# A change to a kernel

A Trainium2 kernel in raw Bass. Each change is traced through the code before it is run; then its result is given, and at the end why.

## The inputs

From the reference program:

~~~python
D_MODEL = 1024
BATCH = 1
SEQ = 256
DEPTH = 2
CHUNK = 128
EPS = 1e-6
A_GROUPS = 4
A_GROUP_DIM = 128
A_WIDTH = A_GROUPS * A_GROUP_DIM
B_HEADS = 4
B_KEY_DIM = 64
B_VAL_DIM = 128
B_QK_WIDTH = B_HEADS * B_KEY_DIM
B_V_WIDTH = B_HEADS * B_VAL_DIM
B_GATE_RANK = 16
B_GATE_NORMALIZER = 16.0
EVEN_SPLITS = (A_WIDTH, A_WIDTH, B_QK_WIDTH, B_QK_WIDTH, B_GATE_RANK, B_V_WIDTH, B_V_WIDTH)
EVEN_IN = sum(EVEN_SPLITS)
EVEN_MIX_WIDTH = A_WIDTH + B_V_WIDTH
C_HEADS = 16
C_HEAD_DIM = 64
C_WIDTH = C_HEADS * C_HEAD_DIM
ODD_SPLITS = (C_WIDTH, C_WIDTH, C_WIDTH, C_WIDTH, C_HEADS)
ODD_IN = sum(ODD_SPLITS)
D_FF_DENSE = 2816
N_EXPERTS = 8
TOP_K = 2
D_FF_EXPERT = 3584
N_EVEN = (DEPTH + 1) // 2
N_ODD = DEPTH // 2
GRID_W = 64
CTX_LEN = 256
ROPE_THETA = 10000.0
Q_BLOCK = 128
MLA_HEADS = 4
MLA_Q_RANK = 256
MLA_KV_RANK = 128
MLA_NOPE = 64
MLA_ROPE = 32
MLA_V = 64
DIFF_HEADS = 4
DIFF_QK = 32
DIFF_V = 2 * DIFF_QK
GQA_HEADS = 8
GQA_KV_HEADS = 2
GQA_DIM = 64
def setup_inputs(seed=0):
    out = dict(first_inputs(seed))
    for name, value in second_inputs(seed + 1).items():
        if name != "x":
            out[name + "_2"] = value
    return out
def setup_inputs(seed=0):
    import zlib
    import numpy as np
    out = dict(_drawn_inputs(seed))
    spreads = {}
    factors = {'even_ln_b': 3.379,
     'odd_q_g': 4.427,
     'odd_k_g': 4.613,
     'g_attn_pre_2': 2.837,
     'g_mla_q_2': 8.0,
     'g_mla_kv_2': 6.627,
     'lambda_q2_2': 4.157,
     'lambda_k2_2': 7.056,
     'g_diff_sub_2': 12.034,
     'g_gqa_q_2': 8.0,
     'g_gqa_k_2': 8.0,
     'g_ffn_post_2': 2.896,
     'lambda_q1_2': 4.005,
     'lambda_k1_2': 8.0}
    for name, (base, spread) in spreads.items():
        noise = np.random.default_rng([zlib.crc32(name.encode()), seed]).standard_normal(out[name].shape)
        drawn = base * np.exp(spread * noise) if base else spread * noise
        out[name] = __import__('jax').numpy.asarray(drawn.astype(out[name].dtype))
    for name, factor in factors.items():
        out[name] = (out[name] * factor).astype(out[name].dtype)
    return out
~~~

## The kernel

This version passes the check below. Parts that the changes do not touch are left out, as marked.

~~~python
from contextlib import ExitStack
import numpy as np
import concourse.bass as bass
from concourse import mybir
ALU = mybir.AluOpType
ACT = mybir.ActivationFunctionType
AX = mybir.AxisListType
F32 = mybir.dt.float32
F32R = mybir.dt.float32r
U32 = mybir.dt.uint32
I32 = mybir.dt.int32
P = 128
D = 1024
KT = D // P
T = 256
# ... lines 16 to 21 left out
C_HEADS = 16
# ... lines 23 to 28 left out
GRID_W = 64
# ... lines 30 to 36 left out
N_EVEN_IN, N_ODD_IN, N_IN, N_IN_KV, N_ADA = 21, 33, 17, 9, 48
# ... lines 38 to 63 left out
TOTAL = sum(n for _, n in stream_order())
# ... lines 65 to 86 left out
class Seen:
    def __init__(self):
        self.count = {}
    def next(self, sem, n=1):
        self.count[sem.name] = self.count.get(sem.name, 0) + n
        return self.count[sem.name]
    def now(self, sem):
        return self.count.get(sem.name, 0)
def build(nc, w_packs, vecs, mats, x_t, ctx_t, w_s_t, b_s_row, ln_g_row, ln_b_row, gate_up, out_t):
    with ExitStack() as stack:
        def sb(name, shape, dt=F32):
            return stack.enter_context(nc.sbuf_tensor(name, shape, dt))
        made = {}
        def ev(name):
            if name not in made:
                made[name] = stack.enter_context(nc.semaphore(name))
            return made[name]
        raw = sb("raw", [P, RING, PACK])
        w_hi = sb("w_hi", [P, RING, PACK], F32R)
        w_lo = sb("w_lo", [P, RING, PACK], F32R)
        lat = sb("lat", [P, KT, T])
        con = sb("con", [P, KT, T])
        h_hi = sb("h_hi", [P, KT, T], F32R)
        h_lo = sb("h_lo", [P, KT, T], F32R)
        tmp = sb("tmp", [P, KT, T])
# ... lines 112 to 118 stand in the diff
        logit, sg, prod = (logit_sg[:, n * 2 * T:(n + 1) * 2 * T].rearrange("p (a t) -> p a t", t=T) for n in range(3))
        f_hi = sb("f_hi", [P, 2, T], F32R)
        f_lo = sb("f_lo", [P, 2, T], F32R)
        mod = sb("mod", [P, 2, N_ADA, 2])
        gains = sb("gains", [P, 2, 4, KT, 2])
        small = sb("small", [P, 64])
# ... lines 125 to 131 left out
        def V(name, j=None):
            a, n = VEC[name]
            return vec[:, a:a + n] if j is None else vec[:, a + j:a + j + 1]
        def M(name):
            a, n = MAT[name]
            return mat[:, a:a + n]
# ... lines 138 to 177 left out
        OC = part(T)
        ONC = part(T)
        OF = part(T)
# ... lines 181 to 191 left out
        SLOT_GATE = small[:, 52:53]
# ... lines 193 to 201 left out
        ZR = part(8, T)
        KPE = part(T)
        psum = [stack.enter_context(nc.psum_tensor(f"bank{b}", [P, 512], F32)) for b in range(8)]
        def half(b, j):
            return psum[b][:, j * T:(j + 1) * T]
# ... lines 207 to 218 left out
        hi_done, lo_done, pack_used = ev("hi_done"), ev("lo_done"), ev("pack_used")
# ... lines 220 to 265 left out
        def _(sp):
# ... lines 267 to 273 left out
            for first, count in stream_order():
                done = 0
                while done < count:
# ... lines 277 to 287 left out
                    if n == RING:
                        sp.dma_start(mat[:], mats).then_inc(ev("mat_in"), 16)
                        sp.dma_start(lat[:].rearrange("p k t -> p (k t)"), x_t).then_inc(ev("lat_in"), 16)
# ... lines 291 to 298 left out
            sp.dma_start(out_t, lat[:].rearrange("p k t -> p (k t)")).then_inc(ev("stored"), 16)
            sp.wait_ge(ev("stored"), 16)
        @block.tensor
        def _(pe):
            seen = Seen()
            pos = [0]
            lin = [0]
            wide = [0]
            def mm3(out, a_hi, a_lo, first, last, w_slot, cols, swap=False, check=False):
                hi, lo = w_hi[:, w_slot, cols], w_lo[:, w_slot, cols]
                for n, (x, y) in enumerate(((hi, a_hi), (hi, a_lo), (lo, a_hi))):
                    if swap:
                        x, y = y, x
                    ins = pe.matmul(out, x, y, start=first and n == 0, stop=last and n == 2, skip_group_check=check)
                return ins
            def linear():
                s = pos[0] % RING
                pe.wait_ge(lo_done, pos[0] + 1)
                if lin[0] >= 2:
# ... lines 318 to 323 stand in the diff
                lin[0] += 1
            def linear_tokens(bank, width=512):
                for q in range(4):
# ... lines 327 to 334 left out
                    ins.then_inc(pack_used, 1)
                    pos[0] += 1
                wide[0] += 2
            def lin_all_read():
# ... lines 339 to 350 stand in the diff
                def up(s, par, p):
                    if not isinstance(s, int) or up_base + s >= 2:
                        pe.wait_ge(ev("act_ready"), up_base + s - 1)
                    for w in range(2):
# ... lines 355 to 360 stand in the diff
                def down(s, par, p, first=False, last=False):
                    pe.wait_ge(lo_done, p + 1)
                    pe.wait_ge(ev("act_ready"), up_base + s + 1)
                    slot = (base + par[1]) % RING
# ... lines 365 to 370 stand in the diff
                down(0, (0, 4), base + 4, first=True)
                assert (steps - 2) % 2 == 0
# ... lines 373 to 379 left out
            def attention(kind):
# ... lines 381 to 383 left out
                pe.wait_ge(ev("qk_ready"), seen.next(ev("qk_ready")))
                def scores(u):
                    i, c = units[u]
                    hd, n = heads[i], n_keys(c) * P
                    if u >= 4:
                        pe.wait_ge(ev("exp_done"), seen.now(ev("exp_done")) + u - 3)
# ... lines 390 to 399 left out
                def turn(u):
                    i, c = units[u]
                    pe.wait_ge(ev("prob_ready"), seen.now(ev("prob_ready")) + u + 1)
                    if u >= 2:
                        pe.wait_ge(ev("prob_t_ready"), seen.now(ev("prob_t_ready")) + u - 1)
# ... lines 405 to 407 left out
                def values(i):
                    hd = heads[i]
                    bank, row, w = hd["out"]
                    pe.wait_ge(ev("prob_t_ready"), seen.now(ev("prob_t_ready")) + 2 * i + 2)
                    pair = sum(h["last"] for h in heads[:i])
# ... lines 413 to 555 left out
            pe.wait_ge(ev("cond_ready"), seen.next(ev("cond_ready")))
            def ada(g, j, p):
                if not isinstance(g, int) or g >= 3:
                    pe.wait_ge(ev("ada_row"), g - 2)
                for q in range(4):
# ... lines 561 to 565 left out
                    ins.then_inc(pack_used, 1)
            def ada_turn(g, j):
                pe.wait_ge(ev("ada_row"), g + 1)
                for q in range(4):
                    col = bass.ds(g * 8 + 2 * q, 2)
# ... lines 571 to 581 left out
                    ada_turn(i * 3 + (j - 1), (j - 1) % 3)
            ada_turn(ADA_GROUPS - 1, 2)
            pos[0] = 2 * N_ADA
# ... lines 585 to 591 stand in the diff
                linear_tokens(bank)
            for _ in range(8):
                linear()
# ... lines 595 to 633 left out
                        ins = pe.matmul(o, ST[r:r + 64, h // 2, :], QI[r:r + 64, h // 2, :], start=False, stop=True)
            ins.then_inc(ev("gla_out"), 1)
            pe.wait_ge(ev("squares"), seen.next(ev("squares")))
# ... lines 637 to 651 stand in the diff
                linear_tokens(bank)
            for _ in range(8):
                linear()
            lin_all_read()
            for _ in range(2):
                pe.wait_ge(ev("squares"), seen.next(ev("squares")))
                for k in range(8):
# ... lines 659 to 669 stand in the diff
            for t in range(2):
                ins = pe.transpose(psum[7][:, t * 8:t * 8 + 8], RLT[0:N_EXP, t * P:(t + 1) * P], M("ident")[0:N_EXP, 0:N_EXP])
            ins.then_inc(ev("logits_turned"), 1)
            pe.wait_ge(ev("chosen"), 1)
            pe.matmul(psum[7][:, 0:N_EXP], M("mask01"), SEL[:, 0, :], start=True, stop=True)
            pe.matmul(psum[7][:, 8:8 + N_EXP], M("ones"), SEL[:, 0, :], start=True, stop=False)
# ... lines 676 to 681 left out
            with pe.If(n > P):
                dense_experts(pos[0])
            with pe.Else():
# ... lines 685 to 697 stand in the diff
                            linear()
                    pe.wait_ge(ev("squares"), seen.next(ev("squares")))
                    pe.wait_ge(ev("wide_read"), wide[0])
                    pe.matmul(half(0, 0), M("ones"), sq[:, 0, :], start=True, stop=True)
                    ins = pe.matmul(half(1, 0), M("block64"), sq[:, 1, :], start=True, stop=True)
# ... lines 703 to 707 left out
                    ins.then_inc(ev("sum_ready"), 1)
                    pe.wait_ge(ev("latent_split"), seen.next(ev("latent_split")))
# ... lines 710 to 721 left out
                    ins.then_inc(pack_used, 1)
                    pos[0] += 1
                    if not only_kv:
# ... lines 725 to 730 left out
                        ins.then_inc(pack_used, 1)
                        pos[0] += 1
                    if stream == "latents":
                        pe.wait_ge(ev("rope_in"), seen.next(ev("rope_in")))
                        for n, (rot, _, _, rows, x) in enumerate(ROPED):
                            if n >= 2:
                                pe.wait_ge(ev("rope_out"), seen.now(ev("rope_out")) + n - 1)
                            width = x.shape[1] * T
                            pe.matmul(psum[4 + n % 2][0:rows, 0:width], M(rot)[0:rows, 0:rows], x, start=True, stop=True)\
                              .then_inc(ev("rotated"), 1)
                        seen.next(ev("rope_out"), len(ROPED))
                    if only_kv:
                        continue
# ... lines 744 to 758 stand in the diff
            seen = Seen()
            steps = [0]
            nsplit = [0]
            nlin = [0]
            def A(out, in_, func, **kw):
                return act.activation(out, in_, func, **kw)
            def step(ins):
                steps[0] += 1
                ins.then_inc(ev("act_step"), 1)
            def settle():
                act.wait_ge(ev("act_step"), steps[0])
            def wait(name, n=1):
                act.wait_ge(ev(name), seen.next(ev(name), n))
            def split_at(p, slot, turn, reuse):
                act.wait_ge(raw_in[slot], 16 * turn + 16)
                if reuse:
                    act.wait_ge(pack_used, p - RING + 1)
                    act.wait_ge(lo_done, p - RING + 1)
                A(w_hi[:, slot, :], raw[:, slot, :], ACT.Copy).then_inc(hi_done, 1)
# ... lines 778 to 782 left out
            def lin_wait():
                split_to(2 * N_ADA + nlin_pos[0] + AHEAD)
                nlin_pos[0] += 1
                act.wait_ge(pack_used, 2 * N_ADA + nlin_pos[0])
                b = 4 + nlin[0] % 2
                nlin[0] += 1
                return b
# ... lines 790 to 795 stand in the diff
            def tokens_wide(bank, outs, func=ACT.Copy):
                for _ in range(4):
                    split_to(2 * N_ADA + nlin_pos[0] + AHEAD)
                    nlin_pos[0] += 1
                act.wait_ge(pack_used, 2 * N_ADA + nlin_pos[0])
# ... lines 801 to 803 left out
                    ins.then_inc(ev("wide_read"), 1)
                nwide[0] += 2
            def rsqrt_of(out, in_, scale, bias, sem):
# ... lines 807 to 817 stand in the diff
                        A(h_hi[:, k, :], tmp[:, k, :], ACT.Identity, bias=shift(k)).then_inc(ev("h_hi_ready"), 1)
            def split_tmp():
                for k in range(KT):
                    wait("scaled")
                    A(h_hi[:, k, :], tmp[:, k, :], ACT.Copy).then_inc(ev("h_hi_ready"), 1)
            def skip_linears(n):
                for _ in range(n):
                    split_to(2 * N_ADA + nlin_pos[0] + AHEAD)
                    nlin_pos[0] += 1
                    nlin[0] += 1
            def ffn(n_steps):
# ... lines 829 to 832 left out
                def one(s, par, off, it):
                    act.wait_ge(pack_used, first + 2 if isinstance(s, int) and s == 0 else s * 3 + (first + 1))
                    if not isinstance(s, int) or base + s >= 2:
                        act.wait_ge(ev("act_ready"), base + s - 1)
                    A(sg[:, par, :], half(4 + par, 0), ACT.Silu).then_inc(ev("silu_done"), 1)
# ... lines 838 to 844 left out
                last = p0 + 3 * n_steps >= TOTAL
# ... lines 846 to 876 left out
            def experts(sparse):
# ... lines 878 to 911 left out
                with act.Fori(0, N_EXP) as e:
# ... lines 913 to 921 left out
                    if sparse:
                        act.wait_ge(ev("m_choice_turned"), e + 1)
                        A(choice_t[:], half(7, 0), ACT.Copy)
                        A(SLOT_GATE, psum[7][:, T:T + 1], ACT.Copy).then_inc(ev("m_choice_t"), 1)
# ... lines 926 to 936 left out
                    if sparse:
                        act.wait_ge(pack_used, e * EXP_PACKS + (base + EXP_PACKS))
                        act.wait_ge(ev("m_choice_t"), e + 2)
                        for c in range(2):
                            ins = A(Y_HI[:, 4 * c:4 * c + 4, :], psum[2 + c][:, :].rearrange("p (k s) -> p k s", s=P), ACT.Copy,
                                    scale=SLOT_GATE)
                        ins.then_inc(ev("m_y_hi"), 1)
            act.wait_ge(ev("vec_in"), 16)
            A(cond_s[:].rearrange("p k s -> p (k s)"), V("cond"), ACT.Silu).then_inc(ev("cond_silu"), 1)
            split_to(RING)
            def ada_row(g, j):
                act.wait_ge(pack_used, g * 4 + 4)
                if not isinstance(g, int) or g >= 3:
                    act.wait_ge(ev("ada_turned"), g - 2)
                A(ada_rows[0:2, j, :], psum[4 + j][0:2, :], ACT.Copy).then_inc(ev("ada_row"), 1)
# ... lines 952 to 959 left out
                    ada_row(i * 3 + (3 + j), j)
            nsplit[0] = 2 * N_ADA + AHEAD
# ... lines 962 to 968 stand in the diff
            for t in range(2):
                fm(KTT[:, t, :])
# ... lines 971 to 977 left out
            for t in range(2):
                A(GX[:, t, :], half(6, t), ACT.Identity, bias=V("gate_bias", t)).then_inc(ev("gx_ready"), 1)
# ... lines 980 to 982 left out
            A(QQ, QQ, ACT.Ln, bias=V("one")).then_inc(ev("softplus_ready"), 1)
# ... lines 984 to 986 left out
            A(small[:, 16:18], small[:, 16:18], ACT.Exp, scale=-0.5).then_inc(ev("rstd_ready"), 1)
            wait("diffs_ready")
            A(EK, EK, ACT.Exp, scale=-1.0 / 16).then_inc(ev("exps_ready"), 1)
            A(QQ, QQ, ACT.Exp, scale=1.0 / 16).then_inc(ev("exps_ready"), 1)
            A(QI, G[:, :, P:2 * P], ACT.Exp, scale=1.0 / 16).then_inc(ev("exps_ready"), 1)
            A(KD, KD, ACT.Exp, scale=-1.0 / 16).then_inc(ev("exps_ready"), 1)
            wait("gla_out")
            for b in range(2):
                ins = A(sq[:, b:4:2, :], psum[4 + b][:, :].rearrange("p (a t) -> p a t", a=2), ACT.Square)
                if b == 1:
                    ins.then_inc(ev("squares"), 1)
            for b in range(2):
                step(A(tmp[:, b:4:2, :], psum[4 + b][:, :].rearrange("p (a t) -> p a t", a=2), ACT.Copy))
            settle()
            wait("sum_ready")
            for b in range(2):
                step(A(sq[:, 4 + 2 * b:6 + 2 * b, :], psum[b][:, :].rearrange("p (a t) -> p a t", a=2), ACT.Ln,
                       scale=1.0 / P, bias=V("eps")))
            settle()
# ... lines 1006 to 1016 stand in the diff
            for t in range(8):
                fm(OK[:, t, :])
# ... lines 1019 to 1022 left out
            act.wait_ge(ev("lin_read"), nlin[0])
            A(OF[0:C_HEADS], OF[0:C_HEADS], ACT.Identity, bias=V("forget_bias")[0:C_HEADS]).then_inc(ev("f_ready"), 1)
# ... lines 1025 to 1027 left out
            A(ONC[0:C_HEADS], ONC[0:C_HEADS], ACT.Ln, bias=V("one")[0:C_HEADS]).then_inc(ev("softplus_ready"), 1)
            for which, x in enumerate((OQ, OK)):
                if which:
                    wait("qk_scaled")
                A(sq[:], x, ACT.Square).then_inc(ev("squares"), 1)
                wait("sum_ready")
                for b in range(4):
                    step(A(sq[:, 2 * b:2 * b + 2, :], psum[b][:, :].rearrange("p (a t) -> p a t", a=2), ACT.Ln,
                           scale=1.0 if which == 0 else 1.0 / 64, bias=V("eps64") if which == 0 else V("eps")))
                settle()
                A(sq[:], sq[:], ACT.Exp, scale=-0.5).then_inc(ev("rs_ready"), 1)
# ... lines 1039 to 1046 stand in the diff
            wait("top_diff")
            A(small[:, 24:26], small[:, 24:26], ACT.Exp).then_inc(ev("top_exp"), 1)
            split_to(2 * N_ADA + nlin_pos[0] + AHEAD)
# ... lines 1050 to 1052 left out
                experts(sparse=False)
            with act.Else():
                experts(sparse=True)
# ... lines 1056 to 1062 stand in the diff
                    k0 = T if stream == "context" else 0
                    col = 1 - s
# ... lines 1065 to 1071 stand in the diff
                        fm(KD2[:, t, k0:k0 + T])
                    fm(ZR[:, 1, :])
                    rows = slice(k0 // P, k0 // P + 2)
# ... lines 1075 to 1082 left out
                    act.wait_ge(ev("lin_read"), nlin[0])
                    act.wait_ge(ev("wide_read"), nwide[0])
                    n = 2 if only_kv else 8
                    A(sq[:, 0:n, :], ZR[:, 0:n, :], ACT.Square).then_inc(ev("squares"), 1)
                    wait("sum_ready")
# ... lines 1088 to 1096 left out
                    A(sq[:, 0:n, :], sq[:, 0:n, :], ACT.Exp, scale=-0.5).then_inc(ev("rs_ready"), 1)
                    wait("latents_normed")
                    n = 1 if only_kv else 3
                    A(h_hi[:, 0:n, :], tmp[:, 0:n, :], ACT.Copy).then_inc(ev("latents_hi"), 1)
                    split_to(2 * N_ADA + nlin_pos[0] + AHEAD)
                    nlin_pos[0] += 1
                    act.wait_ge(pack_used, 2 * N_ADA + nlin_pos[0])
# ... lines 1104 to 1108 left out
                    if not only_kv:
                        split_to(2 * N_ADA + nlin_pos[0] + AHEAD)
                        nlin_pos[0] += 1
                        act.wait_ge(pack_used, 2 * N_ADA + nlin_pos[0])
                        for b in range(2):
                            A(QM[0:MLA_QK, 2 * b:2 * b + 2, :], psum[2 + b][0:MLA_QK, :].rearrange("p (a t) -> p a t", a=2),
                              ACT.Copy, scale=MLA_SCALE).then_inc(ev("qm_ready"), 1)
# ... lines 1116 to 1120 left out
                    A(sq[:, 0:2, :], tmp[:, 2:4, :], ACT.Square).then_inc(ev("squares"), 1)
                    wait("sum_ready")
                    step(A(sq[:, 2:4, :], psum[0][:, :].rearrange("p (a t) -> p a t", a=2), ACT.Ln, scale=1.0 / 64, bias=V("eps")))
                    settle()
# ... lines 1125 to 1142 stand in the diff
            steps = [0]
            nsplit = [0]
# ... lines 1145 to 1150 stand in the diff
            def settle():
                v.wait_ge(ev("dve_step"), steps[0])
            def link(ins):
                step(ins)
                settle()
            def wait(name, n=1):
                v.wait_ge(ev(name), seen.next(ev(name), n))
            def split_at(p, slot, reuse):
                v.wait_ge(hi_done, p + 1)
                if reuse:
                    v.wait_ge(pack_used, p - RING + 1)
                v.tensor_tensor(w_lo[:, slot, :], raw[:, slot, :], w_hi[:, slot, :].bitcast(F32), ALU.subtract)\
                    .then_inc(lo_done, 1)
            def split_to(p):
                while nsplit[0] < min(p, TOTAL):
# ... lines 1166 to 1187 stand in the diff
                    .then_inc(ev("h_ready"), 1)
            def others_read(n, tokens=0):
                for _ in range(n):
                    split_to(2 * N_ADA + npos[0] + AHEAD)
                    npos[0] += 1
                nlin[0] += n - tokens
                nwide[0] += tokens // 2
            def add_linears(x):
                for m in range(KT):
                    split_to(2 * N_ADA + npos[0] + AHEAD)
                    npos[0] += 1
                    v.wait_ge(pack_used, 2 * N_ADA + npos[0])
# ... lines 1200 to 1207 stand in the diff
                split_to(2 * N_ADA + npos[0] + AHEAD)
                p0 = nsplit[0]
                def one(s, par, off, it):
                    v.wait_ge(ev("silu_done"), base + s + 1)
                    if not isinstance(s, int) or base + s >= 2:
                        v.wait_ge(pack_used, s * 3 + (start - 1))
                    v.tensor_tensor(prod[:, par, :], sg[:, par, :], half(4 + par, 1), ALU.mult).then_inc(ev("prod_done"), 1)
# ... lines 1215 to 1224 left out
                last = p0 + 3 * n_steps >= TOTAL
# ... lines 1226 to 1236 left out
            def experts(sparse):
# ... lines 1238 to 1245 left out
                def product(g, p):
                    v.wait_ge(ev("m_silu"), g + 1)
                    v.wait_ge(pack_used, p)
# ... lines 1249 to 1283 left out
                def add(n):
                    v.wait_ge(ev("m_scattered"), n + 1)
                    for b in range(4):
                        ins = v.tensor_tensor(lat[:, 2 * b:2 * b + 2, :], lat[:, 2 * b:2 * b + 2, :],
                                              psum[SCATTER_BANKS[b]][:, :].rearrange("p (a t) -> p a t", a=2), ALU.add)
                    ins.then_inc(ev("m_added"), 1)
# ... lines 1290 to 1344 left out
                if sparse:
# ... lines 1346 to 1352 left out
                    zero = V("zero")
# ... lines 1354 to 1382 left out
            def attention(kind, pair_done):
                heads, n_keys = heads_and_keys(kind)
                pair = 0
# ... lines 1386 to 1493 left out
            v.tensor_tensor(VN, VN, LNB.unsqueeze(1).to_broadcast([P, 2, A_W]), ALU.add).then_inc(ev("vn_ready"), 1)
# ... lines 1495 to 1503 left out
            v.sem_inc(ev("decays_ready"), 1)
# ... lines 1505 to 1522 left out
            wait("rs_ready")
# ... lines 1524 to 1527 left out
            for k in range(KT):
                src = U[:, k, :] if k < 4 else OG[:, k - 4, :]
                v.tensor_copy(tmp[:, k, :], src).then_inc(ev("scaled"), 1)
            for k in range(KT):
                low_part(k)
# ... lines 1533 to 1552 stand in the diff
            wait("rs_ready")
            v.scalar_tensor_tensor(OK, OK, V("odd_k_g"), sq[:], ALU.mult, ALU.mult).then_inc(ev("qk_ready"), 1)
            def odd_pair(hd):
                t = hd["tile"]
                v.tensor_tensor(tmp[:, t, :], half(hd["out"][0], 0), OO[:, t, :], ALU.mult).then_inc(ev("pair_read"), 1)
            attention("odd", odd_pair)
            v.wait_ge(ev("pair_read"), seen.next(ev("pair_read"), 8))
            def hand_on():
                for k in range(KT):
                    v.sem_inc(ev("scaled"), 1)
# ... lines 1563 to 1590 left out
            v.sem_inc(ev("chosen"), 1)
# ... lines 1592 to 1597 left out
            v.sem_inc(ev("routed"), 1)
# ... lines 1599 to 1601 left out
                experts(sparse=False)
            with v.Else():
                experts(sparse=True)
# ... lines 1605 to 1611 stand in the diff
                    only_kv = l == 1 and stream == "context"
                    k0 = T if stream == "context" else 0
                    col = 1 - s
                    norm(x, lambda k: gains[:, l, 0, k, col:col + 1], lambda k: mod[:, l, k, col:col + 1])
                    others_read(N_IN_KV if only_kv else N_IN, 4)
                    wait("rs_ready")
# ... lines 1618 to 1623 left out
                    v.sem_inc(ev("latents_normed"), 1)
# ... lines 1625 to 1637 left out
                    if stream == "latents":
                        v.sem_inc(ev("rope_in"), 1)
                        for n, (_, cos, sin, rows, z) in enumerate(ROPED):
# ... lines 1641 to 1646 left out
                            v.wait_ge(ev("rope_out"), seen.next(ev("rope_out")))
# ... lines 1648 to 1651 left out
                    if only_kv:
                        v.sem_inc(ev("context_keys_ready"), 1)
                        continue
                    v.sem_inc(ev("qk_ready"), 1)
                    def pair(hd):
                        t, b = hd["tile"], hd["out"][0]
                        if hd["kind"] == "diff":
                            link(v.tensor_scalar(sq[:, 4 + t, :], half(b, 1), neg_lam[:, l:l + 1], None, ALU.mult))
                            v.tensor_tensor(tmp[:, t, :], half(b, 0), sq[:, 4 + t, :], ALU.add).then_inc(ev("pair_read"), 1)
                        else:
                            v.tensor_copy(tmp[:, t, :], half(b, 0)).then_inc(ev("pair_read"), 1)
                    attention(stream, pair)
                    v.wait_ge(ev("pair_read"), seen.next(ev("pair_read"), 8))
                    v.sem_inc(ev("diff_ready"), 1)
                    wait("rs_ready")
# ... lines 1667 to 1680 stand in the diff
    pad = -n % P
    if pad:
        w = np.concatenate([w, np.zeros((k, pad), w.dtype)], axis=1)
# ... lines 1684 to 1769 left out
def _matrices():
# ... lines 1771 to 1781 left out
    for name, dim, first in (("mla", 32, 64), ("diff", 32, 0), ("gqa", 64, 0)):
# ... lines 1783 to 1786 left out
        row, col = (token // GRID_W).astype(np.float32), (token % GRID_W).astype(np.float32)
# ... lines 1788 to 1830 left out
~~~

## The check

Each version is built for the chip and then run in the instruction-level simulator with its race detector on. The run must end, and the outputs must be finite and agree with the reference within bounds. A version can fail by a data race, a semaphore race, a deadlock, NaN or inf, wrong values, a read of memory that it has not written, or a refusal by the build. The simulator fills memory that was never written with NaN and refuses most reads of bytes that still belong to an earlier tile.

## Change 1, to the kernel above

~~~diff
--- before.py
+++ after.py
@@ -112,7 +112,7 @@
         sq = sb("sq", [P, KT, T])
         vec = sb("vec", [P, N_VEC])
         mat = sb("mat", [P, N_MAT])
-        rs = sb("rs", [P, T])
+        rs2 = sb("rs", [P, 2, T])
         prob = sb("prob", [P, 2, 512])
         prob_t = sb("prob_t", [P, 2, 4 * T])
         logit_sg = sb("logit_sg_prod", [P, 6 * T])
@@ -318,6 +318,7 @@
                     pe.wait_ge(ev("lin_read"), lin[0] - 1)
                 b = 4 + lin[0] % 2
                 for k in range(KT):
+                    input_tile(k)
                     ins = mm3(half(b, 0), h_hi[:, k, :], h_lo[:, k, :], k == 0, k == KT - 1, s, slice(k * P, (k + 1) * P))
                 ins.then_inc(pack_used, 1)
                 pos[0] += 1
@@ -339,12 +340,36 @@
                 pe.wait_ge(ev("lin_read"), lin[0])
                 if wide[0]:
                     pe.wait_ge(ev("wide_read"), wide[0])
-            def norm_sum(tiles=KT):
-                for k in range(tiles):
-                    if k % 2 == 0:
+            def norm_pair(n):
+                for k in (2 * n, 2 * n + 1):
+                    ins = pe.matmul(half(6, 0), M("ones"), sq[:, k, :], start=k == 0, stop=k == KT - 1)
+                if n == 3:
+                    ins.then_inc(ev("sum_ready"), 1)
+            def norm_sum():
+                for n in range(4):
+                    pe.wait_ge(ev("squares"), seen.next(ev("squares")))
+                    norm_pair(n)
+            def out_linears(added):
+                base = lin[0]
+                def pair(n):
+                    if added:
                         pe.wait_ge(ev("squares"), seen.next(ev("squares")))
-                    ins = pe.matmul(half(6, 0), M("ones"), sq[:, k, :], start=k == 0, stop=k == tiles - 1)
-                ins.then_inc(ev("sum_ready"), 1)
+                    else:
+                        pe.wait_ge(ev("lin_read"), base + 2 * n + 2)
+                    norm_pair(n)
+                for m in range(KT):
+                    linear()
+                    if m in (3, 5, 7):
+                        pair((m - 3) // 2)
+                pair(3)
+            fresh = [None]
+            def input_comes():
+                fresh[0] = seen.next(ev("h_ready"), KT) - KT
+            def input_tile(k):
+                if fresh[0] is not None:
+                    pe.wait_ge(ev("h_ready"), fresh[0] + k + 1)
+                    if k == KT - 1:
+                        fresh[0] = None
             def ffn(steps):
                 base = pos[0]
                 up_base = seen.now(ev("act_ready"))
@@ -355,6 +380,7 @@
                         pe.wait_ge(lo_done, p + w + 1)
                         slot = (base + (3 * par[1] - 1 if par[1] else 0) + w) % RING
                         for k in range(KT):
+                            input_tile(k)
                             ins = mm3(half(4 + par[0], w), h_hi[:, k, :], h_lo[:, k, :], k == 0, k == KT - 1,
                                       slot, slice(k * P, (k + 1) * P))
                         ins.then_inc(pack_used, 1)
@@ -365,6 +391,8 @@
                     for m in range(KT):
                         ins = mm3(half(m // 2, m % 2), f_hi[:, par[0], :], f_lo[:, par[0], :],
                                   first and m % 2 == 0, last, slot, slice(m * P, (m + 1) * P), check=True)
+                        if last and m in (1, 3, 5):
+                            ins.then_inc(ev("bank_down"), 1)
                     ins.then_inc(pack_used, 1)
                 up(0, (0, 0), base)
                 up(1, (1, 1), base + 2)
@@ -585,7 +613,7 @@
             pe.wait_ge(ev("lam_prod"), seen.next(ev("lam_prod")))
             pe.matmul(psum[6][:, 0:4], M("ones")[0:32, :], small[0:32, 0:4], start=True, stop=True).then_inc(ev("lam_sum"), 1)
             norm_sum()
-            pe.wait_ge(ev("h_ready"), seen.next(ev("h_ready"), KT))
+            input_comes()
             for _ in range(5):
                 linear()
             for bank in (0, 2):
@@ -637,15 +665,13 @@
             for b in range(2):
                 ins = pe.matmul(psum[b][:, :], M("ones"), sq[:, 2 * b:2 * b + 2, :], start=True, stop=True)
             ins.then_inc(ev("sum_ready"), 1)
-            pe.wait_ge(ev("h_ready"), seen.next(ev("h_ready"), KT))
-            for m in range(KT):
-                linear()
-            norm_sum()
-            pe.wait_ge(ev("h_ready"), seen.next(ev("h_ready"), KT))
+            input_comes()
+            out_linears(True)
+            input_comes()
             lin_all_read()
             ffn(FF_STEPS)
             norm_sum()
-            pe.wait_ge(ev("h_ready"), seen.next(ev("h_ready"), KT))
+            input_comes()
             for _ in range(17):
                 linear()
             for bank in (0, 2):
@@ -659,11 +685,9 @@
                     ins = pe.matmul(half(k // 2, k % 2), M("block64"), sq[:, k, :], start=True, stop=True)
                 ins.then_inc(ev("sum_ready"), 1)
             attention("odd")
-            pe.wait_ge(ev("h_ready"), seen.next(ev("h_ready"), KT))
-            for m in range(KT):
-                linear()
-            norm_sum()
-            pe.wait_ge(ev("h_ready"), seen.next(ev("h_ready"), KT))
+            input_comes()
+            out_linears(True)
+            input_comes()
             linear()
             lin_all_read()
             pe.wait_ge(ev("logits_ready"), 1)
@@ -685,13 +709,16 @@
                 sparse_experts(pos[0])
             pos[0] += N_EXP * EXP_PACKS
             norm_sum()
+            downs = [0]
             for l in range(2):
                 for stream in ("context", "latents"):
                     only_kv = l == 1 and stream == "context"
                     norm_sum()
-                    pe.wait_ge(ev("h_ready"), seen.next(ev("h_ready"), KT))
+                    input_comes()
                     for _ in range(5):
                         linear()
+                    if downs[0]:
+                        pe.wait_ge(ev("x_part"), 12 + 8 * downs[0])
                     linear_tokens(0, 384)
                     if not only_kv:
                         for _ in range(8):
@@ -744,15 +771,14 @@
                     attention(stream)
                     pe.wait_ge(ev("squares"), seen.next(ev("squares")))
                     pe.matmul(psum[0][:, :], M("block64"), sq[:, 0:2, :], start=True, stop=True).then_inc(ev("sum_ready"), 1)
-                    pe.wait_ge(ev("h_ready"), seen.next(ev("h_ready"), KT))
-                    for m in range(KT):
-                        linear()
+                    input_comes()
+                    out_linears(False)
                     norm_sum()
-                    norm_sum()
-                    pe.wait_ge(ev("h_ready"), seen.next(ev("h_ready"), KT))
+                    input_comes()
                     lin_all_read()
                     ffn(FF_STEPS)
                     norm_sum()
+                    downs[0] += 1
             assert pos[0] == TOTAL
         @block.scalar
         def _(act):
@@ -790,6 +816,8 @@
             nlin_pos = [0]
             nwide = [0]
             nffn = [0]
+            nrs = [0]
+            ndown = [0]
             def fm(out, func=ACT.Copy, **kw):
                 b = lin_wait()
                 A(out, half(b, 0), func, **kw).then_inc(ev("lin_read"), 1)
@@ -807,11 +835,15 @@
                 step(A(out, in_, ACT.Ln, scale=scale, bias=bias))
                 settle()
                 A(out, out, ACT.Exp, scale=-0.5).then_inc(sem, 1)
-            def norm(x, shift=None):
+            def squares(x, parts=False):
                 for k in range(0, KT, 2):
+                    if parts:
+                        wait("x_part")
                     A(sq[:, k:k + 2, :], x[:, k:k + 2, :], ACT.Square).then_inc(ev("squares"), 1)
+            def norm(shift=None):
                 wait("sum_ready")
-                rsqrt_of(rs[:], half(6, 0), 1.0 / D, V("eps"), ev("rs_ready"))
+                rsqrt_of(rs2[:, nrs[0] % 2, :], half(6, 0), 1.0 / D, V("eps"), ev("rs_ready"))
+                nrs[0] += 1
                 if shift is not None:
                     for k in range(KT):
                         wait("scaled")
@@ -962,7 +994,8 @@
             wait("lam_sum")
             A(small[:, 4:8], psum[6][:, 0:4], ACT.Exp).then_inc(ev("lam_exp"), 1)
             act.wait_ge(ev("lat_in"), 16)
-            norm(lat, lambda k: V("zero"))
+            squares(lat)
+            norm(lambda k: V("zero"))
             fm(GLR)
             for t in range(2):
                 fm(QT[:, t, :], scale=0.125)
@@ -1006,11 +1039,12 @@
             A(sq[:, 4:8, :], sq[:, 4:8, :], ACT.Exp, scale=-0.5).then_inc(ev("rs_ready"), 1)
             split_tmp()
             skip_linears(KT)
-            wait("x_ready")
-            norm(lat, lambda k: V("zero"))
+            squares(lat, parts=True)
+            norm(lambda k: V("zero"))
             ffn(FF_STEPS)
-            wait("x_ready")
-            norm(lat, lambda k: V("zero"))
+            ndown[0] += 1
+            squares(lat, parts=True)
+            norm(lambda k: V("zero"))
             fm(OF)
             for t in range(8):
                 fm(OQ[:, t, :])
@@ -1039,8 +1073,8 @@
             attention("odd")
             split_tmp()
             skip_linears(KT)
-            wait("x_ready")
-            norm(lat, lambda k: V("zero"))
+            squares(lat, parts=True)
+            norm(lambda k: V("zero"))
             fm(RLT)
             act.wait_ge(ev("lin_read"), nlin[0])
             act.sem_inc(ev("logits_ready"), 1)
@@ -1056,7 +1090,8 @@
             nlin_pos[0] += N_EXP * EXP_PACKS
             nsplit[0] += N_EXP * EXP_PACKS
             wait("x_ready")
-            norm(lat)
+            squares(lat)
+            norm()
             for l in range(2):
                 for s, (stream, x) in enumerate((("context", con), ("latents", lat))):
                     only_kv = l == 1 and stream == "context"
@@ -1065,7 +1100,10 @@
                     if (l, s) == (0, 0):
                         act.wait_ge(ev("con_in"), 16)
                         wait("x_ready")
-                    norm(x, lambda k: mod[:, l, k, col:col + 1])
+                    if l == 1:
+                        act.wait_ge(ev("x_part"), seen.now(ev("x_part")) - (4 if stream == "context" else 0))
+                    squares(x)
+                    norm(lambda k: mod[:, l, k, col:col + 1])
                     fm(ZR[:, 0, :])
                     fm(KPE)
                     for t in range(2):
@@ -1125,18 +1163,23 @@
                     A(sq[:, 2:4, :], sq[:, 2:4, :], ACT.Exp, scale=-0.5).then_inc(ev("rs_ready"), 1)
                     split_tmp()
                     for m in range(KT):
-                        fm(ZR[:, m, :])
-                    act.wait_ge(ev("lin_read"), nlin[0])
-                    norm(ZR)
-                    wait("x_ready")
-                    norm(x, lambda k: mod[:, l, 24 + k, col:col + 1])
+                        b = lin_wait()
+                        A(ZR[:, m, :], half(b, 0), ACT.Copy)
+                        A(sq[:, m, :], half(b, 0), ACT.Square).then_inc(ev("lin_read"), 1)
+                    norm()
+                    squares(x, parts=True)
+                    norm(lambda k: mod[:, l, 24 + k, col:col + 1])
                     ffn(FF_STEPS)
-                    act.wait_ge(pack_used, 2 * N_ADA + nlin_pos[0])
                     for b in range(4):
-                        step(A(ZR[:, 2 * b:2 * b + 2, :], psum[b][:, :].rearrange("p (a t) -> p a t", a=2), ACT.Copy))
-                    settle()
-                    norm(ZR)
-                    wait("x_ready")
+                        if b < 3:
+                            act.wait_ge(ev("bank_down"), 3 * ndown[0] + b + 1)
+                        else:
+                            act.wait_ge(pack_used, 2 * N_ADA + nlin_pos[0])
+                        A(sq[:, 2 * b:2 * b + 2, :], psum[b][:, :].rearrange("p (a t) -> p a t", a=2), ACT.Square)\
+                            .then_inc(ev("squares"), 1)
+                    ndown[0] += 1
+                    norm()
+                    seen.next(ev("x_part"), 4)
         @block.vector
         def _(v):
             seen = Seen()
@@ -1145,6 +1188,8 @@
             npos = [0]
             nlin = [0]
             nwide = [0]
+            nrs = [0]
+            nx = [0]
             def step(ins):
                 steps[0] += 1
                 ins.then_inc(ev("dve_step"), 1)
@@ -1166,22 +1211,22 @@
                     n = nsplit[0]
                     split_at(n, n % RING, n >= RING)
                     nsplit[0] += 1
-            def norm(x, gain, shift=None, out=None):
+            def next_rs():
                 wait("rs_ready")
-                out = tmp if out is None else out
-                for k in range(KT):
-                    ins = v.scalar_tensor_tensor(out[:, k, :], x[:, k, :], gain(k), rs[:], ALU.mult, ALU.mult)
-                    if shift is not None:
-                        ins.then_inc(ev("scaled"), 1)
-                    else:
-                        step(ins)
-                if shift is None:
-                    settle()
-                    return
+                nrs[0] += 1
+                return rs2[:, (nrs[0] - 1) % 2, :]
+            def norm(x, gain, shift):
+                rs = next_rs()
+                def scale(k):
+                    v.scalar_tensor_tensor(tmp[:, k, :], x[:, k, :], gain(k), rs, ALU.mult, ALU.mult).then_inc(ev("scaled"), 1)
+                scale(0)
+                scale(1)
                 for k in range(KT):
                     wait("h_hi_ready")
                     v.scalar_tensor_tensor(h_lo[:, k, :], tmp[:, k, :], shift(k), h_hi[:, k, :].bitcast(F32), ALU.add,
                                            ALU.subtract).then_inc(ev("h_ready"), 1)
+                    if k + 2 < KT:
+                        scale(k + 2)
             def low_part(k):
                 wait("h_hi_ready")
                 v.tensor_tensor(h_lo[:, k, :], tmp[:, k, :], h_hi[:, k, :].bitcast(F32), ALU.subtract)\
@@ -1200,8 +1245,10 @@
                     b = 4 + nlin[0] % 2
                     nlin[0] += 1
                     v.tensor_tensor(x[:, m, :], x[:, m, :], half(b, 0), ALU.add).then_inc(ev("lin_read"), 1)
-                v.wait_ge(ev("lin_read"), nlin[0])
-                v.sem_inc(ev("x_ready"), 1)
+                    if m % 2:
+                        v.wait_ge(ev("lin_read"), nlin[0])
+                        v.sem_inc(ev("x_part"), 1)
+                        nx[0] += 1
             def ffn(n_steps):
                 base = seen.now(ev("silu_done"))
                 start = 2 * N_ADA + npos[0]
@@ -1533,20 +1580,21 @@
             add_linears(lat)
             norm(lat, lambda k: V("g_even_ffn", k), lambda k: V("zero"))
             ffn(FF_STEPS)
-            def add_down():
-                v.wait_ge(pack_used, 2 * N_ADA + npos[0])
-                for b in range(4):
-                    step(v.tensor_tensor(lat[:, 2 * b:2 * b + 2, :], lat[:, 2 * b:2 * b + 2, :],
-                                         psum[b][:, :].rearrange("p (a t) -> p a t", a=2), ALU.add))
-                settle()
-                v.sem_inc(ev("x_ready"), 1)
-            add_down()
+            for b in range(4):
+                if b < 3:
+                    v.wait_ge(ev("bank_down"), b + 1)
+                else:
+                    v.wait_ge(pack_used, 2 * N_ADA + npos[0])
+                v.tensor_tensor(lat[:, 2 * b:2 * b + 2, :], lat[:, 2 * b:2 * b + 2, :],
+                                psum[b][:, :].rearrange("p (a t) -> p a t", a=2), ALU.add).then_inc(ev("x_part"), 1)
+            nx[0] += 4
+            v.wait_ge(ev("x_part"), nx[0])
             norm(lat, lambda k: V("g_odd_mix", k), lambda k: V("zero"))
             others_read(N_ODD_IN, 8)
             wait("f_ready")
             log_sigmoid(OF[0:C_HEADS], ONC[0:C_HEADS], OF[0:C_HEADS], T)
-            link(v.memset(rs[:], 1.0))
-            link(v.tensor_tensor_scan(OC[0:C_HEADS], rs[0:C_HEADS, :], OF[0:C_HEADS], 0.0, ALU.mult, ALU.add))
+            link(v.memset(logit[:, 0, :], 1.0))
+            link(v.tensor_tensor_scan(OC[0:C_HEADS], logit[0:C_HEADS, 0, :], OF[0:C_HEADS], 0.0, ALU.mult, ALU.add))
             link(v.tensor_scalar(ONC[0:C_HEADS], OC[0:C_HEADS], -1.0, None, ALU.mult))
             wait("rs_ready")
             v.scalar_tensor_tensor(OQ, OQ, V("odd_q_g"), sq[:], ALU.mult, ALU.mult).then_inc(ev("qk_scaled"), 1)
@@ -1605,7 +1653,10 @@
             npos[0] += N_EXP * EXP_PACKS
             nsplit[0] += N_EXP * EXP_PACKS
             v.sem_inc(ev("x_ready"), 1)
-            norm(lat, lambda k: V("g_final", k), out=lat)
+            rs = next_rs()
+            for k in range(KT):
+                step(v.scalar_tensor_tensor(lat[:, k, :], lat[:, k, :], V("g_final", k), rs, ALU.mult, ALU.mult))
+            settle()
             v.sem_inc(ev("x_ready"), 1)
             for l in range(2):
                 for s, (stream, x) in enumerate((("context", con), ("latents", lat))):
@@ -1667,14 +1718,23 @@
                     link(v.scalar_tensor_tensor(tmp[:, 2:4, :], tmp[:, 2:4, :], g_sub[:, l:l + 1], sq[:, 2:4, :], ALU.mult, ALU.mult))
                     hand_on()
                     others_read(KT)
-                    def post(which):
-                        norm(ZR, lambda k: gains[:, l, which, k, col:col + 1])
-                        link(v.tensor_tensor(x[:], x[:], tmp[:], ALU.add))
-                        v.sem_inc(ev("x_ready"), 1)
-                    post(1)
+                    def post(which, y):
+                        rs = next_rs()
+                        for k in range(KT):
+                            v.scalar_tensor_tensor(tmp[:, k, :], y(k), gains[:, l, which, k, col:col + 1], rs, ALU.mult, ALU.mult)\
+                                .then_inc(ev("post_scaled"), 1)
+                            if k % 2 and k > 1:
+                                add(k - 3)
+                        add(KT - 2)
+                        v.wait_ge(ev("x_part"), nx[0])
+                    def add(k):
+                        v.wait_ge(ev("post_scaled"), seen.next(ev("post_scaled"), 2))
+                        v.tensor_tensor(x[:, k:k + 2, :], x[:, k:k + 2, :], tmp[:, k:k + 2, :], ALU.add).then_inc(ev("x_part"), 1)
+                        nx[0] += 1
+                    post(1, lambda k: ZR[:, k, :])
                     norm(x, lambda k: gains[:, l, 2, k, col:col + 1], lambda k: mod[:, l, 24 + k, col:col + 1])
                     ffn(FF_STEPS)
-                    post(3)
+                    post(3, lambda k: half(k // 2, k % 2))
             v.sem_inc(ev("out_ready"), 1)
 def _column_packs(w):
     k, n = w.shape
~~~

### Trace

1. Hunks in order.
 - `rs` becomes `rs2`, two [P, T] slots.
 - `linear` and `up` call `input_tile(k)`, which waits on `h_ready` per tile.
 - PE gets `norm_pair`, `norm_sum`, `out_linears` (bank 6 half 0, `sq`, `squares`, `lin_read`, `sum_ready`).
 - The last `down` increments `bank_down` at m = 1, 3, 5.
 - Call sites use `input_comes`. `linear_tokens(0, 384)` gets a wait on `x_part`.
 - ACT's `norm` is split into `squares(x, parts)` and `norm(shift)`. ZR and its square now come from banks 4/5, and FFN squares come from banks 0-3.
 - DVE gets `next_rs`, an interleaved `norm`, `x_part` in `add_linears`, adds per bank, and a new `post`/`add` using `post_scaled`. The scan takes its ones from `logit`.

2. `x_part` counts. DVE: even `add_linears` gives 4, even down adds 8, odd `add_linears` 12, then 4 + 4 per full stream. ACT's `seen` gets 4, 8, 12, then 4 from `squares(x, parts=True)` and 4 from `seen.next(ev("x_part"), 4)`. At l = 1 context ACT waits for 28 - 4 = 24, and `con` was final at 20. At l = 1 latents it waits for 28. PE waits `12 + 8 * downs[0]`: 20, 28, 28. Each value covers DVE's reads of banks 0-3 in `post(3)`, because `add` waits on `post_scaled` first. The counts agree.

3. `bank_down` gives three per FFN. DVE waits for 1, 2, 3 in the even FFN. ACT waits for `3 * ndown[0] + b + 1` with `ndown` = 1 first, so 4, 5, 6. Bank b is closed by m = 2b + 1 while PE writes later banks, so no two engines share one. Bank 3 waits on `pack_used`.

4. Is an `rs2` slot overwritten while DVE reads it? `post(1)` reads slot A. ACT's next norm writes B, after all four x parts. The norm for `post(3)` returns to A, long after `post(1)`. The next stream's norm may run during `post(3)`, but it writes B, last read before `h_ready`. ACT and DVE take one slot per norm, so parity matches.

5. `input_tile` waits `fresh + k + 1` for k = 0..7 in the first pack and then clears. In `ffn`, `up(0, ...)` consumes it outside the loop. Outside the experts, h_hi/h_lo are rewritten only after `sum_ready`. In `out_linears` that increment follows all eight linears on PE, whose matmuls complete in program order by the Trainium skill's TensorE page. No overwrite.

6. Bank 6 half 0. ACT's `settle()` after Ln precedes its next `squares`, and PE waits for those squares. For `out_linears(False)`, `pair(0)` follows a linear that waited on `h_ready`. Closed.

7. New `post`: at k = 3 `add(0)` needs `post_scaled` 2; k = 5 gives 4, k = 7 gives 6, and `add(6)` gives 8. `scalar_tensor_tensor` has one PSUM tensor (`half(k // 2, k % 2)`) and `rs` in SBUF, which is legal. `norm` then reads x after `v.wait_ge(ev("x_part"), nx[0])`. Closed.

8. `x_ready`: the increments removed from `add_linears`, `add_down` and `post` match the ACT waits removed. Two increments remain around the final norm, met by two ACT waits.

9. `out_linears(False)`: `pair(0)` after m = 3 waits for `lin_read` = base + 2. ACT reads tile m inside its loop right after `lin_wait`, whose splits for m = 0 and 1 need at most packs already used, given AHEAD <= RING. No cycle.

10. `out_linears(True)`: PE runs linears 0-3, then `pair(0)` waits for `squares`. `pack_used` then stands at B + 4, with B the first linear's pack. ACT's order is `split_tmp()`, `skip_linears(KT)`, `squares(lat, parts=True)`. Can ACT leave `skip_linears` while only four packs are used? The eighth trip calls `split_to` with B + 7 + AHEAD. Its last pack is B + 6 + AHEAD, and `split_at` waits `act.wait_ge(pack_used, p - RING + 1)`, that is B + 7 + AHEAD - RING. That is at most B + 4 only if RING - AHEAD >= 3. Before the change PE ran all eight linears without needing ACT's squares, so any AHEAD <= RING passed.

11. RING and AHEAD are defined in lines left out, so the printed uses must bound them. The FFN loop takes two steps (six packs) with static slots: `slot = (base + (3 * par[1] - 1 ...) + w) % RING`. RING therefore divides 6. A ring of 6 costs 72 KiB in `raw`, `w_hi` and `w_lo`, and slots base..base+4 are distinct from `up(0)` to `down(0)`. RING = 3 or less could never give a workable gap of three.

12. AHEAD with RING = 6: `up(0)` and `up(1)` take four packs before the first down. In ACT's `one(s)` the known count is 3s + 1 past the start for s >= 1. If three packs are split per step, as `p0 + 3 * n_steps` suggests, the last needs AHEAD + 3s + 3 - 6, which equals 3s + 1 at AHEAD = 4. In the ada phase a group is four packs, and the loop body ends in `ada_row`. Splitting group g + 1 before row g ends at 96 + 4, which fits `nsplit[0] = 2 * N_ADA + AHEAD`. Each points to 4. This is inference, not a printed value.

13. At AHEAD = 4 ACT needs B + 7 + 4 - 6 = B + 5. PE has given B + 4 and is stopped in `pair(0)`. DVE can finish adds 0 and 1 and raise `x_part`, but only ACT can square, and ACT sits in `split_at`. PE cannot issue linear 4 until `squares` rises. The cycle is closed on every schedule, first in the even layer. AHEAD = 5 or 6 needs B + 6 or B + 7, equally stuck. AHEAD = 3 needs B + 4 and runs.

14. Remaining: the scan's ones in `logit[:, 0, :]` are written by a linked memset before use, in a range separate from `sg` and `prod`. PE's reads of squares in `sq` are covered by ACT's `sum_ready` wait before each rewrite.

15. Weighing: counts, banks, `rs2` parity and tile waits all close. The one open place is the PE/ACT cycle of steps 10-13, which depends on RING - AHEAD being under 3. The printed arithmetic favours 6 and 4, so the forecast is a hang in the even layer's output linears. If AHEAD is 3 or less the version should pass, the riskiest access then being DVE's late reads of banks 0-3, closed by `pe.wait_ge(ev("x_part"), 12 + 8 * downs[0])`.

Verdict before the run: it deadlocks (chance of passing: 40 in 100).

### Result

The version deadlocked.

~~~text
DeadlockException: Deadlock detected!
simulate(): machine quiescent with 14 timeline(s) still parked — deadlock:
  Core 0: PE waits for ACT, ACT waits for PE.
  The program has branches, so an instruction said to be still to come may never run.
  Core 0: PE is stuck at I-1254 (Matmult, kernel.py:345): squares (Sem125) is 5 and must be >= 6. ACT I-9680 (Activation, kernel.py:790) would add 1, but comes 4 instructions after I-9673, where ACT is stuck; 64 more instructions would add to it.
  Core 0: ACT is stuck at I-9673 (EventSemaphore, just before kernel.py:790): pack_used (Sem108) is 121 and must be >= 122. PE I-1281 (Matmult, kernel.py:312) would add 1, but comes 26 instructions after I-1254, where PE is stuck; 256 more instructions would add to it.
  Core 0: PL is stuck at I-16855 (EventSemaphore): barrier_Pool_Activation_PE_DVE_SP_gather (Sem96) is 0 and must be >= 4. SP I-16852 (Drain, just after kernel.py:299) would add 1, but comes 70 instructions after I-16858, where SP is stuck; 3 more instructions would add to it.
  Core 0: DVE is stuck at I-13272 (TensorTensor, kernel.py:1247): pack_used (Sem108) is 121 and must be >= 122. PE I-1281 (Matmult, kernel.py:312) would add 1, but comes 26 instructions after I-1254, where PE is stuck; 256 more instructions would add to it.
  Core 0: SP is stuck at I-
~~~

## Trying a fix

Step 13 found this cycle. With B = 117, PE at `pair(0)` has used 121 packs and needs `squares` 6 (5 seen); ACT inside `skip_linears(KT)` needs `pack_used` 122. DVE waits for 122 too. The squares must be interleaved with the splits, also at the odd layer's call.

~~~diff
--- before.py
+++ after.py
@@ -836,6 +836,7 @@
                 settle()
                 A(out, out, ACT.Exp, scale=-0.5).then_inc(sem, 1)
-            def squares(x, parts=False):
+            def squares(x, parts=False, linears=0):
                 for k in range(0, KT, 2):
+                    skip_linears(linears)
                     if parts:
                         wait("x_part")
@@ -1039,6 +1040,5 @@
             A(sq[:, 4:8, :], sq[:, 4:8, :], ACT.Exp, scale=-0.5).then_inc(ev("rs_ready"), 1)
             split_tmp()
-            skip_linears(KT)
-            squares(lat, parts=True)
+            squares(lat, parts=True, linears=2)
             norm(lambda k: V("zero"))
             ffn(FF_STEPS)
@@ -1073,6 +1073,5 @@
             attention("odd")
             split_tmp()
-            skip_linears(KT)
-            squares(lat, parts=True)
+            squares(lat, parts=True, linears=2)
             norm(lambda k: V("zero"))
             fm(RLT)
~~~

ACT now splits two trips, then squares one pair. The first square follows trip 1, which needs only packs already used; DVE's adds 0 and 1 need linears 0 and 1, both before `pair(0)`. Later pairs follow the same order, and eight trips keep `nlin` and `nlin_pos` unchanged. The new risk is that ACT holds back splits while waiting on `x_part`, but DVE's matching trip never needs a later one. A hidden fault in the unreached layers weighs more. Chance of passing: 83 in 100.

The patched version passed the check.

The run confirms that the cycle at the even layer's output linears is gone and that the whole version passes in the simulator; the patched version was not run on a chip. The patch cures the fault and keeps the change's overlap. It gives up only the freedom of ACT's later splits to run ahead of `x_part` and the squares. The odd layer's hunk was not run alone, so no run shows its need. The code does: that call has the same eight trips, whose last needs six of the eight packs used while the PE stops after four.

## Why change 1 failed

The deciding rule is from the code: each side waits for an increment that stands behind the other's wait in its own program order. Before the change the PE ran all eight linears before `norm_sum`, so it never needed ACT's squares there.

The splits ahead of square n, counted from 0, now need `pack_used` of only 117 + 2n.

A chip would hang too (not run); the Trainium skill's page on debugging hangs names unsatisfiable semaphore waits as a cause.

The trace in hindsight. Steps 10 and 13 decided it, and they hold: the bound "B + 7 + AHEAD - RING" against the PE's B + 4. Steps 11 and 12 inferred RING 6 and AHEAD 4 from the printed uses, the defining lines being left out. The message confirms only that RING - AHEAD is under 3, not the two values. It also confirms the even layer as the first place. The patched version keeps the rest of the change and passed, so no fault showed in the lines that steps 2 to 9 and 14 cover. The deadlocked run stopped before most of those lines and shows nothing about them.

To carry over. When a producer's loop gains a mid-loop wait on another engine, recount what that engine must itself consume from the same loop, such as ring-slot waits in prefetch splits, before it can raise the awaited semaphore.
